# A change to a kernel

A Trainium2 kernel in Tile. Each change is traced through the code before it is run; then its result is given, and at the end why.

## The inputs

From the reference program:

~~~python
D_MODEL = 1024
BATCH = 1
SEQ = 512
DEPTH = 2
HEAD_DIM = 64
CHUNK = 64
FOX_HEADS = 4
FOX_BLOCK = 128
GLA_HEADS = 4
GLA_LOWRANK = 16
GLA_TAU = 16.0
RET_HEADS = 4
ROPE_THETA = 10000.0
SSD_HEADS = 8
SSD_GROUPS = 2
SSD_STATE = 64
SSD_CONV = 4
SSD_INNER = SSD_HEADS * HEAD_DIM
SSD_CONV_CH = SSD_INNER + 2 * SSD_GROUPS * SSD_STATE
FOX_W = FOX_HEADS * HEAD_DIM
GLA_W = GLA_HEADS * HEAD_DIM
RET_W = RET_HEADS * HEAD_DIM
N_BRANCH = 4
FFN_HIDDEN = ((8 * D_MODEL + 3 * 256 - 1) // (3 * 256)) * 256
NORM_EPS = 1e-6
IN_SPLITS = (FOX_W, FOX_W, FOX_W, FOX_HEADS,
             GLA_W, GLA_W, GLA_W, GLA_LOWRANK, GLA_W,
             RET_W, RET_W, RET_W, RET_W,
             SSD_INNER, SSD_CONV_CH, SSD_HEADS,
             N_BRANCH * D_MODEL)
N_IN = sum(IN_SPLITS)
kernel_name = 'hybrid_fox_gla_ret_ssd_trunk'
~~~

The reference program's inputs, by name, type and shape:

~~~text
x: float32 [1, 512, 1024]
positions: int32 [1, 512]
ln1: float32 [2, 1024]
ln2: float32 [2, 1024]
w_in: float32 [2, 1024, 8220]
fox_bf: float32 [2, 4]
fox_qn: float32 [2, 64]
fox_kn: float32 [2, 64]
gla_w2: float32 [2, 16, 256]
gla_b: float32 [2, 256]
gla_norm: float32 [2, 64]
ret_norm: float32 [2, 64]
ssd_conv_w: float32 [2, 4, 768]
ssd_conv_b: float32 [2, 768]
ssd_dt_bias: float32 [2, 8]
ssd_a_log: float32 [2, 8]
ssd_d: float32 [2, 8]
ssd_norm: float32 [2, 512]
w_up_a: float32 [2, 256, 1024]
w_up_b: float32 [2, 256, 1024]
w_up_c: float32 [2, 256, 1024]
w_up_d: float32 [2, 512, 1024]
w_out: float32 [2, 1024, 1024]
w_ffn_in: float32 [2, 1024, 5632]
w_ffn_out: float32 [2, 2816, 1024]
~~~

## The kernel

This version passes the check below. Parts that the changes do not touch are left out, as marked.

~~~python
import math
from contextlib import ExitStack
import numpy as np
import concourse.bass as bass
import concourse.tile as tile
from concourse import mybir
from concourse._compat import with_exitstack
F32 = mybir.dt.float32
F32R = mybir.dt.float32r
I32 = mybir.dt.int32
AF = mybir.ActivationFunctionType
ALU = mybir.AluOpType
AX = mybir.AxisListType
PSUM = bass.MemoryType.PSUM
P = 128
S = 512
D = 1024
KD = D // P
NB = S // P
FFN = 2816
NF = FFN // P
DEPTH = 2
NH = 4
EPS = 1e-6
BIG = -3.0e38
C_FQ, C_FK, C_FV, C_FF = 0, 256, 512, 768
C_GQ, C_GK, C_GV, C_GLR, C_GR = 772, 1028, 1284, 1540, 1556
C_RQ, C_RK, C_RV, C_RG = 1812, 2068, 2324, 2580
C_Z, C_X, C_DT, C_G = 2836, 3348, 4116, 4124
SLAB = 8
AHEAD = 2
WARM = 10
TILE = 5.2
LAG = 1
PACE = (4.5, 5.0, 5.0, 7.5)
WIDE = 256 + 28
PARTS = (6, 6, 6, 4)
PLAIN = 2
FRONT = 26 * 8 + 24 + 2 * 16 + 32 * 8 + 80 + 64 + 2 * PLAIN * KD
BLOCKS = FRONT + NF * KD
TOKEN = (10, 11, 12, 25, 26, 41, 42)
SLABS = DEPTH * BLOCKS // SLAB
HK = KD // 2
H = S // 2
QUADS = DEPTH * (NF - PLAIN) // 2 * 4
LOGG = np.log(1.0 - 2.0 ** (-5.0 - np.arange(NH, dtype=np.float64)))
def _const_parts():
    i = np.arange(P)
    same = (i[:, None] // 64) == (i[None, :] // 64)
# ... lines 50 to 62 left out
        for half in range(2):
# ... lines 64 to 67 left out
    one = np.ones((P, 1))
# ... lines 69 to 92 left out
def _layout(parts):
    off, at = {}, 0
    for n, w in parts:
        off[n] = (at, w)
        at += w
    return off, at
EXACT_OFF, EXACT_N = _layout([(n, a.shape[1]) for n, a in _const_parts()[0]])
CONST_OFF, CONST_N = _layout([(n, a.shape[1]) for n, a in _const_parts()[1]])
PAR_OFF, PAR_N = _layout([
# ... lines 102 to 104 left out
def _bits8(v):
    m, e = math.frexp(v)
    return math.ldexp(math.floor(m * 256) / 256, e)
def _two_pi_parts():
    r, out = 2 * math.pi, []
    for _ in range(3):
        c = _bits8(r)
        out.append(c)
        r -= c
    return out + [float(np.float32(r))]
@with_exitstack
def trunk(ctx: ExitStack, tc: tile.TileContext, keys, qkeys, xin, pos, wst, wsq, par, ext, cst, out):
    nc = tc.nc
    V, A, G, T = nc.vector, nc.scalar, nc.gpsimd, nc.tensor
    cp = ctx.enter_context(tc.tile_pool(name="cp", bufs=1))
    gap = [ctx.enter_context(tc.tile_pool(name="gap0", bufs=1))]
    wp = ctx.enter_context(tc.tile_pool(name="wp", bufs=3))
    gap.append(ctx.enter_context(tc.tile_pool(name="gap1", bufs=1)))
    bp = ctx.enter_context(tc.tile_pool(name="bp", bufs=1))
    np_ = ctx.enter_context(tc.tile_pool(name="np", bufs=4))
    sp = ctx.enter_context(tc.tile_pool(name="sp", bufs=3))
    pm = ctx.enter_context(tc.tile_pool(name="pm", bufs=4, space=PSUM))
    px = ctx.enter_context(tc.tile_pool(name="px", bufs=4, space=PSUM))
    uid = [0]
    def nm(s):
        uid[0] += 1
        return f"{s}{uid[0]}"
    def pad(pool, n):
        pool.tile([P, n // 4], F32, tag=nm("pad"), name=nm("pad"))
    def piece(tag, shift=0):
        t = wp.tile([P, SLAB * P + 64], F32R, tag=tag, name=nm(tag))
        return t[:, shift:shift + SLAB * P]
    pools = {}
    def phase(**bufs):
        if not pools:
            for g, n in zip(gap, (32, 256)):
                if n:
                    pad(g, n)
        st = ExitStack()
        pad(st.enter_context(tc.tile_pool(name=nm("gap"), bufs=1)), 128 if "fp" in bufs else 64)
        for n, b in bufs.items():
            pools[n] = st.enter_context(tc.tile_pool(name=nm(n), bufs=b, reuse_waits="tile"))
        return st
    def mixers():
        return phase(gp=2, vp=2, bd=1, tp=33)
    def TT(dtype=F32):
        return pools["tp"].tile([P, S], dtype, tag="t", name=nm("t"))
    def NT(dtype=F32):
        return np_.tile([P, S], dtype, tag="n", name=nm("n"))
    def FT(shape, dtype=F32):
        return pools["fp"].tile(shape, dtype, tag="f", name=nm("f"))
    def MM():
        return pm.tile([P, S], F32, tag="mm", name=nm("mm"))
    def MX():
        return px.tile([P, S], F32, tag="mx", name=nm("mx"))
    def SM(shape, tag, bufs=None):
        return sp.tile(shape, F32, tag=tag, name=nm(tag), bufs=bufs)
    def chunked(ap, n=NB):
        return ap.rearrange("p (c t) -> p c t", c=n)
    def mm(o, l, r, start, stop):
        T.matmul(o, lhsT=l, rhs=r, start=start, stop=stop, skip_group_check=True)
    def mm3(o, l, r, start, stop):
        (lh, ll), (rh, rl) = l, r
        mm(o, lh, rh, start, False)
        mm(o, lh, rl, False, False)
        mm(o, ll, rh, False, stop)
    def mm2(o, l, r, start, stop):
        pairs = [(a, r) for a in l] if isinstance(l, tuple) else [(l, b) for b in r]
        for i, (a, b) in enumerate(pairs):
            mm(o, a, b, start and i == 0, stop and i == 1)
    def split(src, hi, lo):
        seen["copy"] = A.copy(out=hi, in_=src)
        V.tensor_tensor(out=lo, in0=src, in1=hi.bitcast(F32), op=ALU.subtract)
        return hi, lo
    def split_tile(t):
        return split(t, TT(F32R), TT(F32R))
    def split_small(t, shape, tag):
        return split(t, sp.tile(shape, F32R, tag=tag + "h", name=nm(tag), bufs=1), sp.tile(shape, F32R, tag=tag + "l", name=nm(tag), bufs=1))
    seen = {"set": None, "last": None}
    def order(a, b):
        tc.add_manual_dep(a.ins, b.ins.name, mybir.DependencyInfo(mybir.DependencyClass.NoSync, mybir.DependencyReason.DATA), reason="table")
    def act(out, in_, func, **kw):
        want = {AF.Ln: "natural_log_exp_and_others", AF.Exp: "natural_log_exp_and_others", AF.Silu: "silu_and_others", AF.Sin: "silu_and_others", AF.Sigmoid: "sigmoid_and_others"}.get(func)
        pre = None
        if want and want != seen["set"]:
            pre = A.preload_act_table_set(want)
            if seen["last"] is not None:
                order(pre, seen["last"])
            seen["set"] = want
            seen["pre"] = pre
        i = A.activation(out=out, in_=in_, func=func, **kw)
        if want:
            order(i, seen["pre"])
            seen["last"] = i
        return i
    raw, ready = [], []
    cap = [SLABS]
    def load():
        n = len(raw)
        if n < SLABS:
            t = wp.tile([P, SLAB * P], F32, tag="wr", name=nm("wr"), bufs=2)
            for h in halves(n):
                nc.sync.dma_start(out=t[:, h], in_=wst[n][:, h])
            raw.append(t)
    def halves(n):
        cuts = (0, 4, 8) if n == 0 else (0, 8)
        return [slice(a * P, b * P) for a, b in zip(cuts, cuts[1:])]
    def convert():
        n = len(ready)
        if n < SLABS:
            far = n % (BLOCKS // SLAB) in TOKEN
            hi, lo = (piece("wh", 16), piece("wl", 48)) if far else (piece("wh"), piece("wl"))
            for h in halves(n):
                split(raw[n][:, h], hi[:, h], lo[:, h])
            ready.append((hi, lo))
            raw[n] = None
    def ahead(n):
        while len(ready) < min(SLABS, cap[0], n):
            if len(raw) == len(ready):
                load()
            convert()
    def block(*key, width=1):
        n = len(keys)
        if n % SLAB == 0:
            ahead(n // SLAB + AHEAD)
            if n // SLAB:
                ready[n // SLAB - 1] = None
        for i in range(width):
            keys.append(key[:-1] + (key[-1] + i * P,))
        i = n % SLAB
        hi, lo = ready[n // SLAB]
        sl = slice(i * P, (i + width) * P)
        return hi[:, sl], lo[:, sl]
    def wide(l, k):
        if k % 3 == 0:
            n = len(keys)
            assert n % SLAB == 0
            ahead(n // SLAB + AHEAD)
            keys.extend([("wide", l, k, 0)] * SLAB)
        hi, lo = ready[len(keys) // SLAB - 1]
        assert (len(keys) // SLAB - 1) % (BLOCKS // SLAB) in TOKEN
        sl = slice((k % 3) * WIDE, (k % 3 + 1) * WIDE)
        return hi[:, sl], lo[:, sl]
    scope = mixers()
    x = cp.tile([P, KD, S], F32, name="x")
    pr = cp.tile([P, DEPTH, PAR_N], F32, name="pr")
# ... lines 251 to 263 left out
    cs = cp.tile([P, CONST_N], F32, name="cs")
    cr = cp.tile([P, EXACT_N], F32R, name="cr")
    posi = []
    def fetch(out, in_):
        order(nc.sync.dma_start(out=out, in_=in_), behind)
    def constants():
        fetch(pr[:, 0, w:], par[:, 0, w:])
        for o in range(0, EXACT_N, S):
            n = min(S, EXACT_N - o)
            t = TT()
            fetch(t[:, :n], ext[:, o:o + n])
            G.tensor_copy(out=cr[:, o:o + n], in_=t[:, :n])
        fetch(cs, cst)
        posi.append(TT(I32))
        fetch(posi[0], pos)
        fetch(pr[:, 1:], par[:, 1:])
# ... lines 280 to 285 left out
    def C(n):
        o, w = CONST_OFF[n]
        return cs[:, o:o + w]
    def R(n):
        o, w = EXACT_OFF[n]
        return cr[:, o:o + w]
# ... lines 292 to 300 left out
    eps, one, hpi = C("eps"), C("one"), C("hpi")
    cosT = cp.tile([P, S], F32, name="cosT")
    sinT = cp.tile([P, S], F32, name="sinT")
    def rotary():
        ang = TT()
        V.tensor_copy(out=ang, in_=posi.pop())
        V.tensor_scalar(out=ang, in0=ang, scalar1=C("inv"), scalar2=None, op0=ALU.mult)
        n = TT()
        V.tensor_scalar(out=n, in0=ang, scalar1=1.0 / (2 * math.pi), scalar2=12582912.0, op0=ALU.mult, op1=ALU.add)
        V.tensor_scalar(out=n, in0=n, scalar1=-12582912.0, scalar2=None, op0=ALU.add)
        for c in _two_pi_parts():
            V.scalar_tensor_tensor(out=ang, in0=n, scalar=-c, in1=ang, op0=ALU.mult, op1=ALU.add)
        V.tensor_scalar(out=ang, in0=ang, scalar1=3.1415925, scalar2=-3.1415925, op0=ALU.min, op1=ALU.max)
# ... lines 314 to 316 left out
    def newton(r, total, width, a=None):
        a = TT() if a is None else a
        V.scalar_tensor_tensor(out=a, in0=total, scalar=width * EPS, in1=r, op0=ALU.add, op1=ALU.mult)
        V.scalar_tensor_tensor(out=a, in0=a, scalar=-0.5 / width, in1=r, op0=ALU.mult, op1=ALU.mult)
        V.scalar_tensor_tensor(out=r, in0=a, scalar=1.5, in1=r, op0=ALU.add, op1=ALU.mult)
    def rstd_of(total, width):
        r = NT()
        act(out=r, in_=total, func=AF.Ln, scale=1.0 / width, bias=eps)
        act(out=r, in_=r, func=AF.Exp, scale=-0.5)
        newton(r, total, width, NT())
        return r
    class Norm:
        def __init__(self, gain, shift=0):
            self.gain = gain
            self.hi, self.lo = (self.room(t, shift) for t in ("xh", "xl"))
            self.part = []
        def room(self, tag, shift):
            t = bp.tile([P, KD * S + P // 2], F32R, tag=tag, name=nm(tag))
            return t[:, shift:shift + KD * S].rearrange("p (k s) -> p k s", k=KD)
        def __getitem__(self, k):
            return self.hi[:, k], self.lo[:, k]
        def feed(self, k, squares=True):
            g = self.gain[:, k:k + 1]
            act(out=self.hi[:, k], in_=x[:, k], func=AF.Copy, scale=g)
            V.scalar_tensor_tensor(out=self.lo[:, k], in0=x[:, k], scalar=g, in1=self.hi[:, k].bitcast(F32), op0=ALU.mult, op1=ALU.subtract)
            if squares:
                self.square(k)
# ... lines 344 to 357 left out
        def rstd(self):
            ps = MM()
            mm2(ps, ones, split(self.sum, NT(F32R), NT(F32R)), True, True)
            self.r = rstd_of(ps, D)
        def turn(self):
            self.rt = SM([P, NB], "rt", 1)
            t = TT()
            V.tensor_tensor(out=chunked(t), in0=chunked(self.r), in1=ident.unsqueeze(1).broadcast_to([P, NB, P]), op=ALU.mult)
            V.tensor_reduce(out=self.rt, in_=chunked(t), axis=AX.X, op=ALU.add)
    def group(name, l, cols, src, nk, hook=None):
        ps = [MX() for _ in cols]
        for k in range(nk):
            if hook and k == 4:
                hook()
            for i, c in enumerate(cols):
                mm3(ps[i], block(name, l, k, c), src[k], k == 0, k == nk - 1)
        return ps
    def proj(name, l, c, src, nk):
        ps = MM()
        for k in range(nk):
            mm3(ps, block(name, l, k, c), src[k], k == 0, k == nk - 1)
        return ps
    def layer(l, n1, scope):
        sbd = pools["bd"].tile([P, 7, 2, P], F32, name=nm("sbd"))
        G.memset(sbd, 0.0)
        gp, vp = pools["gp"], pools["vp"]
        cap[0] = len(keys) // SLAB + FRONT // SLAB
        def PR(n):
            o, w = PAR_OFF[n]
            return pr[:, l, o:o + w]
        fill = []
        owed = [0.0]
        def pull(us):
            owed[0] += us
            while owed[0] > 0 and fill:
                cost, f = fill.pop(0)
                f()
                owed[0] -= cost
        def drain(gen, us):
            for want in gen:
                pull(us * (1 if want is None else want))
        def mix(a, b):
            n = max(len(a), len(b))
            return [t for i in range(n) for l_ in (a, b) for t in l_[i:i + 1]]
# ... lines 402 to 404 left out
        def conv(i, src):
            c = TT()
            V.tensor_scalar(out=c, in0=src, scalar1=cw[:, 18 + i:19 + i], scalar2=cb[:, i:i + 1], op0=ALU.mult, op1=ALU.add)
            for d in (1, 2, 3):
                kk = 3 - d
                V.scalar_tensor_tensor(out=c[:, d:], in0=src[:, :S - d], scalar=cw[:, kk * 6 + i:kk * 6 + i + 1], in1=c[:, d:], op0=ALU.mult, op1=ALU.add)
            act(out=c, in_=c, func=AF.Silu)
            xs[i] = c
        def scaled(ps, scale=None):
            t = TT()
            if scale is None:
                V.tensor_tensor(out=t, in0=ps, in1=n1.r, op=ALU.mult)
            else:
                V.scalar_tensor_tensor(out=t, in0=ps, scalar=scale, in1=n1.r, op0=ALU.mult, op1=ALU.mult)
            return t
        def first():
            for k in range(KD):
                n1.square(k, seen["copy"])
            constants()
# ... lines 424 to 434 left out
        def keep(dst, i, c, scale=None):
            def go():
                dst[i] = scaled(proj("w_in", l, c, n1, KD), scale)
            return TILE, go
        def tokmajor(dst, c, stacked=False):
            st = {}
            def go(half):
                def f():
                    if half == 0:
                        if not stacked:
                            dst.append(vp.tile([P, NB, 256], F32, tag="v", name=nm("v")))
# ... lines 446 to 469 left out
        gv = [vp.tile([P, NB, 256], F32, tag="v", name=nm("v"))]
# ... lines 471 to 478 left out
        for tb in range(NB):
# ... lines 480 to 484 left out
        V.tensor_tensor(out=v12, in0=v12, in1=sg, op=ALU.mult)
# ... lines 486 to 489 left out
        V.tensor_scalar(out=z12, in0=e12, scalar1=2.0, scalar2=None, op0=ALU.add)
        V.reciprocal(out=z12, in_=z12)
        V.tensor_tensor(out=z12, in0=z12, in1=e12, op=ALU.mult)
        V.tensor_tensor(out=e12, in0=z12, in1=z12, op=ALU.mult)
        acc = SM([P, NB, 12], "acc12", 1)
        V.tensor_scalar(out=acc, in0=e12, scalar1=2.0 / 17, scalar2=None, op0=ALU.mult)
        for d in (15, 13, 11, 9, 7, 5, 3):
            V.scalar_tensor_tensor(out=acc, in0=acc, scalar=2.0 / d, in1=e12, op0=ALU.add, op1=ALU.mult)
        V.scalar_tensor_tensor(out=acc, in0=acc, scalar=2.0, in1=z12, op0=ALU.add, op1=ALU.mult)
        s12 = SM([P, NB, 12], "s12", 1)
        V.scalar_tensor_tensor(out=s12, in0=v12, scalar=0.0, in1=acc, op0=ALU.max, op1=ALU.add)
        lf = SM([P, NB, 4], "lf", 1)
        V.tensor_scalar(out=lf, in0=s12[:, :, :4], scalar1=-1.0, scalar2=None, op0=ALU.mult)
        dt = s12[:, :, 4:]
        ea = SM([P, 8], "ea", 1)
        act(out=ea, in_=PR("alog"), func=AF.Exp)
        dta = SM([P, NB, 8], "dta", 1)
        V.scalar_tensor_tensor(out=dta, in0=dt, scalar=-1.0, in1=ea.unsqueeze(1).broadcast_to([P, NB, 8]), op0=ALU.mult, op1=ALU.mult)
        glrT = sp.tile([96, S], F32R, tag="glrT", name=nm("glrT"), bufs=1)
        G.memset(glrT.bitcast(F32), 1.0)
        w2 = sp.tile([96, 256], F32R, tag="w2", name=nm("w2"), bufs=1)
        A.copy(out=w2, in_=PR("w2")[:96])
        V.tensor_tensor(out=w2[64:], in0=PR("w2")[64:96], in1=w2[64:].bitcast(F32), op=ALU.subtract)
        ps = MX()
        for tb in range(NB):
            T.transpose(ps[:16, tb * P:(tb + 1) * P], glr[:, tb], ident)
        A.copy(out=glrT[:16], in_=ps[:16])
        V.tensor_tensor(out=glrT[32:48], in0=ps[:16], in1=glrT[:16].bitcast(F32), op=ALU.subtract)
        A.copy(out=glrT[64:80], in_=ps[:16])
        lfp = SM([P, NB, 4], "lfp", 1)
        V.memset(lfp[:, 0], 0.0)
        for tb in range(1, NB):
            V.tensor_tensor(out=lfp[:, tb], in0=lfp[:, tb - 1], in1=lf[:, tb - 1], op=ALU.add)
        dts = split_small(dta, [P, NB, 8], "dts")
        def stacked_rows(ps, n, blocks, low=None):
            t, r = TT(), TT(F32R)
            if n < 32:
                V.memset(t[:32], 0.0)
            V.tensor_tensor(out=chunked(t[:n]), in0=ps[:n, :P].unsqueeze(1).broadcast_to([n, NB, P]), in1=C(blocks)[:n].unsqueeze(2).broadcast_to([n, NB, P]), op=ALU.mult)
            if low is None:
                G.memset(r[64:].bitcast(F32), 0.0)
            else:
                G.tensor_copy(out=chunked(r[64:]), in_=C(low)[64:].unsqueeze(2).broadcast_to([64, NB, P]))
            A.copy(out=r[:32], in_=t[:32])
            V.tensor_tensor(out=r[32:64], in0=t[:32], in1=r[:32].bitcast(F32), op=ALU.subtract)
            return r
        def headnorm(pos_, gain, gates_, res):
            sq = []
            for po in pos_:
                t = TT()
                act(out=t, in_=po, func=AF.Square)
                sq.append(split_tile(t))
            yield
            pn, r = [], []
            for q in sq:
                ps = MX()
                mm2(ps, bones, q, True, True)
                pn.append(ps)
            yield
            for ps in pn:
                t = TT()
                act(out=t, in_=ps, func=AF.Ln, scale=1.0 / 64, bias=eps)
                r.append(t)
            for j, t in enumerate(r):
                act(out=t, in_=t, func=AF.Exp, scale=-0.5)
                newton(t, pn[j], 64)
                V.scalar_tensor_tensor(out=t, in0=pos_[j], scalar=gain, in1=t, op0=ALU.mult, op1=ALU.mult)
                V.tensor_tensor(out=t, in0=t, in1=gates_[j], op=ALU.mult)
                res[j] = split_tile(t)
        yd = [None] * 4
        def ssd():
            Bt, Ct = xs[4], xs[5]
            pw = MX()
            dflat = tuple(t.rearrange("p c h -> p (c h)") for t in dts)
            mm2(pw[:, :32], lst, dflat, True, True)
            mm2(pw[:, 32:64], ones, dflat, True, True)
            wend = SM([P, NB, 8], "wend", 1)
            act(out=wend.rearrange("p c h -> p (c h)"), in_=pw[:, :32], func=AF.Exp)
# ... lines 568 to 573 left out
            for c in range(NB):
                ts = slice(c * P, (c + 1) * P)
                for g in range(2):
                    gs = slice(64 * g, 64 * g + 64)
                    mm(pcb[g][:, ts], Bt[gs, ts], Ct[gs, ts], True, True)
            for ps in pcb:
                t = TT()
                V.tensor_tensor(out=chunked(t), in0=chunked(ps), in1=Uf.unsqueeze(1).broadcast_to([P, NB, P]), op=ALU.mult)
                cbm.append(t)
            yield
            ps = MX()
            for c in range(NB):
                T.transpose(ps[:, c * P:(c + 1) * P], Bt[:, c * P:(c + 1) * P], ident)
            btok = TT()
            A.copy(out=btok, in_=ps)
            ps = MX()
            mm(ps[:32, :P], dta.rearrange("p c h -> p (c h)"), Uf, True, True)
            rows = stacked_rows(ps, 32, "blk8")
            heads = stacked_rows(ps, 32, "blkc", "blkc")
            ch, cl = (sp.tile([32, P], F32R, tag=n, name=nm(n), bufs=1) for n in ("csh", "csl"))
            split(ps[:32, :P], ch, cl)
            pick = [TT(F32R), TT(F32R)]
            for n, t in enumerate(pick):
                part = selc[:, 4 * n:4 * n + 4]
                G.tensor_copy(out=chunked(t[:64]), in_=part[:64].bitcast(F32).unsqueeze(2).broadcast_to([64, NB, P]))
                for e, a, b in ((V, 64, ch), (G, 96, cl)):
                    e.tensor_tensor(out=chunked(t[a:a + 32]), in0=part[:32].bitcast(F32).unsqueeze(2).broadcast_to([32, NB, P]), in1=b.bitcast(F32).unsqueeze(1).broadcast_to([32, NB, P]), op=ALU.mult)
            sel = TT(F32R)
            G.tensor_copy(out=sel.rearrange("p (r g n) -> p r g n", r=4, g=2), in_=sel8.unsqueeze(3).broadcast_to([P, 4, 2, 64]))
            xdt, xdw = [], []
            for c in range(NB):
                ps = MX()
                for i in range(4):
                    T.transpose(ps[:, i * P:(i + 1) * P], xs[i][:, c * P:(c + 1) * P], ident)
                t = TT()
                V.tensor_tensor(out=chunked(t, 8), in0=chunked(ps, 8), in1=dt[:, c].unsqueeze(2).broadcast_to([P, 8, 64]), op=ALU.mult)
                xdt.append(t)
                if c < NB - 1:
                    w = TT()
                    G.tensor_tensor(out=chunked(w, 8), in0=chunked(t, 8), in1=wend[:, c].unsqueeze(2).broadcast_to([P, 8, 64]), op=ALU.mult)
                    xdw.append(w)
                if c % 2:
                    yield
            hst = [None] * NB
            hp = [TT(), TT()]
            prev = None
            for c in range(NB - 1):
                ps = MX()
                for g in range(2):
                    gs = slice(64 * g, 64 * g + 64)
                    mm(ps[gs, :256], btok[:, c * P + 64 * g:c * P + 64 * g + 64], xdw[c][:, g * 256:(g + 1) * 256], True, True)
                t = hp[c // 2][:, (c % 2) * 256:(c % 2 + 1) * 256]
                if prev is None:
                    V.tensor_copy(out=t, in_=ps[:, :256])
                else:
                    V.tensor_tensor(out=chunked(t, 4), in0=chunked(prev, 4), in1=dec[:, c].unsqueeze(2).broadcast_to([P, 4, 64]), op=ALU.mult)
                    V.tensor_tensor(out=t, in0=t, in1=ps[:, :256], op=ALU.add)
                prev = t
                hst[c + 1] = t
            ce = []
            for r in range(4):
                ps = MX()
                mm(ps[:, P:], sel[:, r * P:(r + 1) * P], rows[:, P:], True, True)
                t = TT()
                act(out=t[:, P:], in_=ps[:, P:], func=AF.Exp)
                G.tensor_tensor(out=t[:, P:], in0=t[:, P:], in1=Ct[:, P:], op=ALU.mult)
                ce.append(t)
                if r % 2:
                    yield
            for i in range(4):
                yd[i] = TT()
            def decays(hf, g):
                ms = []
                for cc in range(2):
                    c = 2 * hf + cc
                    ps = MX()
                    n = 2 * c + g
                    mm(ps, pick[n // 4][:, n % 4 * P:n % 4 * P + P], heads, True, True)
                    t = TT()
                    V.tensor_scalar(out=t, in0=ps, scalar1=0.0, scalar2=None, op0=ALU.min)
                    act(out=t, in_=t, func=AF.Exp)
                    V.tensor_tensor(out=chunked(t), in0=chunked(t), in1=cbm[g][:, c * P:(c + 1) * P].unsqueeze(1).broadcast_to([P, 4, P]), op=ALU.mult)
                    ms.append(t)
                return ms
            def output(hf, g, ms):
                gs = slice(64 * g, 64 * g + 64)
                po = MX()
                pv = po.rearrange("p (i c t) -> p i c t", i=2, c=2)
                cells = [(cc, ii, hh) for cc in range(2) for ii in range(2) for hh in range(2)]
                def out_of(cc, ii, hh):
                    return pv[64 * hh:64 * hh + 64, ii, cc]
                for cc, ii, hh in cells:
                    r = 2 * ii + hh
                    hd = 4 * g + r
                    mm(out_of(cc, ii, hh), xdt[2 * hf + cc][:, hd * 64:(hd + 1) * 64], ms[cc][:, r * P:(r + 1) * P], cc == 0 and ii == 0, False)
                cells = [x for x in cells if 2 * hf + x[0] > 0]
                for cc, ii, hh in cells:
                    r = 2 * ii + hh
                    c = 2 * hf + cc
                    mm(out_of(cc, ii, hh), hst[c][gs, r * 64:(r + 1) * 64], ce[r][gs, c * P:(c + 1) * P], False, (cc, ii) == cells[-1][:2])
                for ii in range(2):
                    i = 2 * g + ii
                    ts = slice(hf * 256, hf * 256 + 256)
                    V.scalar_tensor_tensor(out=yd[i][:, ts], in0=xs[i][:, ts], scalar=PR("dsk")[:, i:i + 1], in1=po[:, ii * 256:(ii + 1) * 256], op0=ALU.mult, op1=ALU.add)
            units = [(hf, g) for hf in range(2) for g in range(2)]
            ms = None
            for n in range(5):
                nxt = decays(*units[n]) if n < 4 else None
                yield
                if n:
                    output(*units[n - 1], ms)
                ms = nxt
            for i in range(4):
                G.tensor_tensor(out=yd[i], in0=yd[i], in1=sz[i], op=ALU.mult)
            yield
            tot = []
            for g in range(2):
                sq = []
                for ii in range(2):
                    t = TT()
                    act(out=t, in_=yd[2 * g + ii], func=AF.Square)
                    sq.append(t)
                V.tensor_tensor(out=sq[0], in0=sq[0], in1=sq[1], op=ALU.add)
                tot.append(split_tile(sq[0]))
            yield
            pn = []
            for g in range(2):
                ps = MX()
                mm2(ps, ones, tot[g], True, True)
                pn.append(ps)
            yield
            for g in range(2):
                r = rstd_of(pn[g], 256)
                for ii in range(2):
                    i = 2 * g + ii
                    V.scalar_tensor_tensor(out=yd[i], in0=yd[i], scalar=PR("sn")[:, i:i + 1], in1=r, op0=ALU.mult, op1=ALU.mult)
                    yd[i] = split_tile(yd[i])
        gq, gk = [None] * 2, [None] * 2
        gates = {}
        yb = [None] * 2
        def gla():
            la, pl = [], []
            for half in range(2):
                ps = MX()
                pv = ps.rearrange("p (c n) -> p c n", c=2)
                for b in range(2):
                    tb = 2 * half + b
                    mm(pv[:, b], glrT[:, tb * P:(tb + 1) * P], w2, True, True)
                pl.append(ps)
                t = TT()
                act(out=t, in_=ps, func=AF.Abs)
                la.append(t)
            for t in la:
                act(out=t, in_=t, func=AF.Exp, scale=-1.0)
            for h_, t in enumerate(la):
                act(out=t, in_=t, func=AF.Ln, bias=one)
                V.scalar_tensor_tensor(out=t, in0=pl[h_], scalar=0.0, in1=t, op0=ALU.min, op1=ALU.subtract)
                la[h_] = t
            yield 2
            qd, ki, ke, dcs = [], [], [], []
            for j in range(2):
                ps = MX()
                for tb in range(NB):
                    o = (tb % 2) * 256 + j * P
                    mm(ps[:, tb * P:(tb + 1) * P], la[tb // 2][:, o:o + P], ubd.bitcast(F32), True, True)
                e = TT()
                act(out=e, in_=ps, func=AF.Exp, scale=1.0 / 16)
# ... lines 741 to 751 left out
                G.tensor_tensor(out=e, in0=gk[j], in1=e, op=ALU.mult)
                qd.append(gq[j])
                ki.append(en)
                ke.append(e)
                dcs.append(dc)
            yield
            at = {}
            for j in range(2):
                pa = [MX(), MX()]
                for tb in range(NB):
                    ts = slice(tb * P, (tb + 1) * P)
                    for half in range(2):
                        hs = slice(64 * half, 64 * half + 64)
                        mm(pa[half][:, ts], ki[j][hs, ts], qd[j][hs, ts], True, True)
                for half, ps in enumerate(pa):
                    t = TT()
                    tv, pv = chunked(t), chunked(ps)
                    G.memset(tv[:64, :, 64:], 0.0)
                    A.copy(out=tv[:64, :, :64], in_=pv[:64, :, :64])
                    V.tensor_copy(out=tv[64:], in_=pv[64:])
                    G.affine_select(out=t, in_=t, pattern=[[0, NB], [1, P]], compare_op=ALU.is_ge, fill=0.0, base=0, channel_multiplier=-1)
                    at[j, half] = t
                yield
            kt = []
            for j in range(2):
                ps = MX()
                for tb in range(NB):
                    T.transpose(ps[:, tb * P:(tb + 1) * P], ke[j][:, tb * P:(tb + 1) * P], ident)
                t = TT()
                A.copy(out=t, in_=ps)
                kt.append(t)
            yield
            pk = [MX(), MX()]
            for par_ in range(2):
                rs = slice(64 * par_, 64 * par_ + 64)
                pv = pk[par_].rearrange("p (c j n) -> p c j n", c=NB, j=2)
                for tb in range(NB):
                    if par_ and tb == NB - 1:
                        continue
                    for j in range(2):
                        for half in range(2):
                            hd = 2 * j + half
                            mm(pv[64 * half:64 * half + 64, tb, j], kt[j][rs, tb * P + 64 * half:tb * P + 64 * half + 64], gv[0][rs, tb, hd * 64:(hd + 1) * 64], True, True)
            for n in range(7):
                pv = pk[n % 2].rearrange("p (c j n) -> p c j n", c=NB, j=2)[:, n // 2]
                for half in range(2):
                    hs = slice(64 * half, 64 * half + 64)
                    if n == 0:
                        V.tensor_copy(out=sbd[hs, 0, :, hs], in_=pv[hs])
                    else:
                        for j in range(2):
                            V.scalar_tensor_tensor(out=sbd[hs, n, j, hs], in0=sbd[hs, n - 1, j, hs], scalar=dcs[j][hs, n:n + 1], in1=pv[hs, j], op0=ALU.mult, op1=ALU.add)
            yield
            pos_ = [MX(), MX()]
            for j, po in enumerate(pos_):
                for tb in range(NB):
                    ts = slice(tb * P, (tb + 1) * P)
                    for half in range(2):
                        hd = 2 * j + half
                        mm(po[64 * half:64 * half + 64, ts], gv[0][:, tb, hd * 64:(hd + 1) * 64], at[j, half][:, ts], tb == 0, False)
            for j, po in enumerate(pos_):
                for n in range(1, 8):
                    cs_ = slice(n * 64, (n + 1) * 64)
                    for half in range(2):
                        hs = slice(64 * half, 64 * half + 64)
                        mm(po[hs, cs_], sbd[hs, n - 1, j, hs], qd[j][hs, cs_], False, n == 7)
            yield
            yield from headnorm(pos_, PR("gn"), gates["r"][:2], yb)
        rq, rk, rv = [None] * 2, [None] * 2, []
        yc = [None] * 2
        def ret():
            pp = []
            sr = [split_tile(t) for t in rq + rk]
            yield 0.8
            for t in sr:
                ps = MX()
                mm2(ps, perm, t, True, True)
                pp.append(ps)
            yield
            for ps, t in zip(pp, rq + rk):
                u = TT()
                V.tensor_tensor(out=u, in0=ps, in1=sinT, op=ALU.mult)
                G.tensor_tensor(out=t, in0=t, in1=cosT, op=ALU.mult)
                V.tensor_tensor(out=t, in0=t, in1=u, op=ALU.add)
            yield
            qd = []
            for j in range(2):
                t = TT()
                G.tensor_tensor(out=chunked(t), in0=chunked(rq[j]), in1=qdec[:, j].unsqueeze(1).broadcast_to([P, NB, P]), op=ALU.mult)
                qd.append(t)
            ms = {}
            for j in range(2):
                pa = [MX(), MX()]
                for tb in range(NB):
                    ts = slice(tb * P, (tb + 1) * P)
                    for half in range(2):
                        hs = slice(64 * half, 64 * half + 64)
                        mm(pa[half][:, ts], rk[j][hs, ts], rq[j][hs, ts], True, True)
                for half, ps in enumerate(pa):
                    t = TT()
                    V.tensor_tensor(out=chunked(t), in0=chunked(ps), in1=dret[:, 2 * j + half].unsqueeze(1).broadcast_to([P, NB, P]), op=ALU.mult)
                    ms[j, half] = t
                yield
            kt = []
            for j in range(2):
# ... lines 857 to 861 left out
                kt.append(t)
            yield
            ps = MX()
            pv = ps[:, :384].rearrange("p (c j n) -> p c j n", c=3, j=2)
            for c in range(3):
                for j in range(2):
# ... lines 868 to 895 left out
        def fox_squares():
            for t in fq + fk:
                u = TT()
                act(out=u, in_=t, func=AF.Square)
                fsq.append(split_tile(u))
        cq = SM([P, 16], "cq", 1)
        frows = []
        def fox_sums():
            ps = MX()
            mm(ps[:, :16], Uf, lf.rearrange("p c h -> p (c h)"), True, False)
            mm(ps[:, :16], ones.bitcast(F32), lfp.rearrange("p c h -> p (c h)"), False, True)
            V.tensor_copy(out=cq, in_=ps[:, :16])
        def fox_rows():
            ps = MX()
            T.transpose(ps[:16, :P], cq, ident)
            frows.append(stacked_rows(ps, 16, "blk4"))
        def fox():
# ... lines 913 to 950 left out
            def score(j, half, qb):
                hd = 2 * j + half
                hs = slice(64 * half, 64 * half + 64)
                W = (qb + 1) * P
# ... lines 955 to 967 left out
                return z
            def value(hd, runs, zs, po):
                ps, W = MX(), 0
                at = []
# ... lines 972 to 978 left out
                for (kb, q0), o in zip(runs, at):
# ... lines 980 to 984 left out
                    mm(po[:, cols], v, lo[:, o:o + n], False, kb >= 2 * (q0 // 2))
            def finish(hd, po, t):
                hs = slice(64 * (hd % 2), 64 * (hd % 2) + 64)
                u = TT()
                A.copy(out=u[:64], in_=po[64:])
                V.tensor_tensor(out=t[hs], in0=po[:64], in1=u[:64], op=ALU.add)
                if hd % 2:
                    ya[hd // 2] = split_tile(t)
# ... lines 993 to 1022 left out
        def silus(cols):
            tiles = []
            gates["r"] = tiles
            def go(i, c):
                def f():
                    tiles.append(scaled(proj("w_in", l, c, n1, KD)))
                    if i == len(cols) - 1:
                        for t in tiles:
                            act(out=t, in_=t, func=AF.Silu)
                return f
            return [(TILE, go(i, c)) for i, c in enumerate(cols)]
        def gate_quad(b, q):
            st = {}
            def go(i):
                def f():
                    if i == 0:
                        st["t"] = gp.tile([P, 4, S], F32, tag="g", name=nm("g"))
                        gates.setdefault(b, []).append(st["t"])
                    ps = proj("w_in", l, C_G + b * D + (4 * q + i) * P, n1, KD)
                    V.tensor_tensor(out=st["t"][:, i], in0=ps, in1=n1.r, op=ALU.mult)
                    if i == 3:
                        act(out=st["t"], in_=st["t"], func=AF.Sigmoid)
                return f
            return [(TILE, go(i)) for i in range(4)]
        def ups(b, ys_, name, quad, first, last):
            def go(d):
                def f():
# ... lines 1050 to 1063 left out
        def up_of(b, q):
            ys_, name = {0: (ya, "w_up_a"), 1: (yb, "w_up_b"), 2: (yc, "w_up_c"), 3: (yd, "w_up_d")}[b]
            return ups(b, ys_, name, q, b == 3, b == 0)
# ... lines 1067 to 1082 left out
        def resid(ps, d, norm):
            V.tensor_tensor(out=x[:, d], in0=ps, in1=x[:, d], op=ALU.add)
            if norm is not None:
                norm.feed(d)
        m = merged
        for i, ps in enumerate(group("w_out", l, [P * d for d in range(4)], m, KD)):
# ... lines 1089 to 1098 left out
        tb_ = {n: tuple(pools["tq"].tile([P, HK, H], F32R, tag=n + h, name=nm(n + h)) for h in "hl") for n in ("t1", "t2", "t3")}
# ... lines 1100 to 1112 left out
            def make(n, f):
                t = FT([P, HK, H])
                for i in range(2):
                    a, b = f(i)
                    V.tensor_tensor(out=t[:, 2 * i:2 * i + 2], in0=a, in1=b, op=ALU.subtract)
                split(t, *tb_[n])
                return t
# ... lines 1120 to 1123 left out
        RIGHT = {1: "b11", 2: "b21", 3: "b22", 4: "t4", 5: "t1", 6: "t2", 7: "t3"}
        LATE = (1, 2, 4)
        OF = {1: "11", 2: "12", 4: "22"}
        def strassen(units):
# ... lines 1128 to 1137 left out
            def load(u):
                for q, (dk, dm) in (("11", (0, 0)), ("12", (HK, 0)), ("21", (0, 1)), ("22", (HK, 1))):
                    if q == "22":
                        t = wp.tile([P, SLAB * P], F32, tag="wr", name=nm("wr"), bufs=2)
                    else:
                        t = pools["rp"].tile([P, SLAB * P], F32, tag="rq", name=nm("rq"))
                    j = len(qkeys) // SLAB
                    for base in (0, FFN):
                        qkeys.extend([("w_ffn_in", l, k + dk, base + (units[u] + dm) * P) for k in range(HK)])
                    nc.sync.dma_start(out=t, in_=wsq[j])
                    st[u][q] = t, j
            def sub(o, a, b, op=ALU.subtract):
                V.tensor_tensor(out=o, in0=a, in1=b, op=op)
                return o
            def LT():
                return pools["lp"].tile([P, SLAB * P], F32R, tag="l", name=nm("l"))
            def early(u, p):
                t, j = st[u][OF[p]]
                lo = piece("wl", 32)
                A.activation(out=lo, in_=t, func=AF.Copy, scale=-1.0)
                G.dma_start(out=lo, in_=wsq[j], accum_op=ALU.add)
                st[u]["lo", p] = lo
            def prep(u, p):
# ... lines 1161 to 1167 left out
                if p == 6:
                    s1 = wp.tile([P, SLAB * P], F32, tag="wr", name=nm("wr"), bufs=2)
# ... lines 1170 to 1181 left out
            def upto(what, n, f, want):
                while done_[what] < min(n, len(stream)):
                    u, p = stream[done_[what]]
                    done_[what] += 1
                    if want(p):
                        f(u, p)
            def begin(i):
                if i < 0:
                    if not done_["early"]:
                        load(0)
                    upto("early", -i, early, lambda p: p in LATE)
                    return
                upto("prep", i + 3, prep, lambda p: True)
                upto("early", i + 6, early, lambda p: p in LATE)
            def product(u, p):
                s = st[u]
                hi, lo = s.pop(p)
                if p in (1, 2, 5):
                    s["abc"[(1, 2, 5).index(p)]] = [MM(), MM()] if p == 1 else [MX(), MX()]
                bank = s["b" if p == 2 else "c" if p in (3, 5) else "a"]
                rh, rl = tb_[RIGHT[p]]
                for g in range(2):
                    for k in range(HK):
                        sl = slice((HK * g + k) * P, (HK * g + k + 1) * P)
                        mm3(bank[g][:, :H], (hi[:, sl], lo[:, sl]), (rh[:, k], rl[:, k]), p in (1, 2, 5) and k == 0, k == HK - 1)
            def collect(u, p, have):
                s = st[u]
                left, right = slice(0, H), slice(H, S)
                def copy(n):
                    for g in range(2):
                        s[n, g] = pools["ep"].tile([P, H], F32, tag="e", name=nm("e"))
                        A.copy(out=s[n, g], in_=s["a"][g][:, :H])
                def plus(n, bank, i, cols):
                    for g in range(2):
                        V.tensor_tensor(out=s["t"][g][:, i, cols], in0=s[bank][g][:, :H], in1=s.pop((n, g)), op=ALU.add)
# ... lines 1217 to 1230 left out
            def run():
                for i, (u, p) in enumerate(stream):
                    begin(i)
                    if i >= len(stream) - 2:
                        ahead(len(keys) // SLAB + AHEAD - len(stream) + 1 + i)
                    product(u, p)
                    collect(u, p, None)
                assert done_["prep"] == len(stream)
            return begin, run
        acts = []
        def swiglu(a, u):
            V.tensor_tensor(out=a, in0=a, in1=n2.r.unsqueeze(1).broadcast_to([P, 2, S]), op=ALU.mult)
            act(out=a, in_=a, func=AF.Silu)
            V.tensor_tensor(out=a, in0=a, in1=u, op=ALU.mult)
            hi, lo = split(a, FT([P, 2, S], F32R), FT([P, 2, S], F32R))
            acts.extend((hi[:, i], lo[:, i]) for i in range(2))
        def ready_for(n):
            m = PLAIN if n == 0 else sum(PARTS[:n])
            return strassen(list(range(m, sum(PARTS[:n + 1]), 2)))
        nn = None
        begin, run = ready_for(0)
        def hook():
            sums()
            begin(-2)
# ... lines 1255 to 1261 left out
        V.tensor_tensor(out=a, in0=a, in1=u, op=ALU.mult)
# ... lines 1263 to 1272 left out
            def done(ps, d):
                t = FT([P, 2, S])[:, 0]
                V.tensor_tensor(out=t, in0=ps, in1=n2.r, op=ALU.mult)
                V.tensor_tensor(out=x[:, d], in0=x[:, d], in1=t, op=ALU.add)
                if end and not last:
                    nn.feed(d)
                elif end:
                    nc.sync.dma_start(out=out[:, d], in_=x[:, d])
# ... lines 1281 to 1319 left out
def _params(inp):
    f = np.float32
    par = np.zeros((P, DEPTH, PAR_N), f)
    def put(l, n, a):
        o, w = PAR_OFF[n]
        par[:a.shape[0], l, o:o + w] = a
    def col(v):
        return v.reshape(-1, P).T
    for l in range(DEPTH):
        put(l, "ln1", col(inp["ln1"][l]))
        put(l, "ln2", col(inp["ln2"][l]))
        for n, s in (("fqn", "fox_qn"), ("fkn", "fox_kn"), ("gn", "gla_norm"), ("rn", "ret_norm")):
            put(l, n, np.tile(inp[s][l], 2)[:, None])
# ... lines 1333 to 1343 left out
def kernel(**inputs):
# ... lines 1345 to 1352 left out
    aps = {n: nc.dram_tensor(f"in_{n}_dram", list(s), t, kind="ExternalInput").ap() for n, (s, t) in shapes.items()}
    out = nc.dram_tensor("out_0_dram", [P, KD, S], F32, kind="ExternalOutput").ap()
# ... lines 1355 to 1381 left out
~~~

## The check

Each version is built for the chip and then run in the instruction-level simulator with its race detector on. The run must end, and the outputs must be finite and agree with the reference within bounds. A version can fail by a data race, a semaphore race, a deadlock, NaN or inf, wrong values, a read of memory that it has not written, or a refusal by the build. The simulator fills memory that was never written with NaN and refuses most reads of bytes that still belong to an earlier tile. Tile gives a tile its slot at its first write; tiles of one tag take their slots in the order in which the code first writes them, while other ready work may be reordered; a deadlock over slots is found when the kernel is built. The race detector takes semaphore waits and drains, with what follows from them, as order. Queue order serves between TensorE's matmuls and transposes, except in the row-tile case below; on another engine it does not order a compute instruction's write after an earlier compute instruction's read, whatever the distance. It also counts as data races, when nothing orders them, two engines on one PSUM bank and 32-partition quadrant, reads included; two matmuls from different row tiles of one tiling mode into one bank and quadrant; and two Pool instructions in which different Q7 cores both read or both write the same 16 partitions, the cores being counted from each operand's start partition. A wait on an engine's compute instruction covers its earlier compute instructions. Most reads of SBUF or PSUM bytes last written under another tensor's name are refused, padding included.

## Change 1, to the kernel above

~~~diff
--- before.py
+++ after.py
@@ -533,7 +533,9 @@
             A.copy(out=r[:32], in_=t[:32])
             V.tensor_tensor(out=r[32:64], in0=t[:32], in1=r[:32].bitcast(F32), op=ALU.subtract)
             return r
-        def headnorm(pos_, gain, gates_, res):
+        def cells(t):
+            return t.rearrange("p (j c t) -> p j c t", j=2, c=NB)
+        def headnorm(pos_, gain, gates_, res, parity=False):
             sq = []
             for po in pos_:
                 t = TT()
@@ -554,6 +556,13 @@
                 act(out=t, in_=t, func=AF.Exp, scale=-0.5)
                 newton(t, pn[j], 64)
                 V.scalar_tensor_tensor(out=t, in0=pos_[j], scalar=gain, in1=t, op0=ALU.mult, op1=ALU.mult)
+                if parity:
+                    for i in range(2):
+                        g = gates_[i].rearrange("p (c n t) -> p c n t", c=NB, n=2)[:, :, j]
+                        V.tensor_tensor(out=g, in0=cells(t)[:, i], in1=g, op=ALU.mult)
+                        if j:
+                            res[i] = split_tile(gates_[i])
+                    continue
                 V.tensor_tensor(out=t, in0=t, in1=gates_[j], op=ALU.mult)
                 res[j] = split_tile(t)
         yd = [None] * 4
@@ -655,22 +664,29 @@
                     V.tensor_tensor(out=chunked(t), in0=chunked(t), in1=cbm[g][:, c * P:(c + 1) * P].unsqueeze(1).broadcast_to([P, 4, P]), op=ALU.mult)
                     ms.append(t)
                 return ms
+            po_ = []
             def output(hf, g, ms):
-                gs = slice(64 * g, 64 * g + 64)
-                po = MX()
-                pv = po.rearrange("p (i c t) -> p i c t", i=2, c=2)
-                cells = [(cc, ii, hh) for cc in range(2) for ii in range(2) for hh in range(2)]
-                def out_of(cc, ii, hh):
-                    return pv[64 * hh:64 * hh + 64, ii, cc]
-                for cc, ii, hh in cells:
-                    r = 2 * ii + hh
-                    hd = 4 * g + r
-                    mm(out_of(cc, ii, hh), xdt[2 * hf + cc][:, hd * 64:(hd + 1) * 64], ms[cc][:, r * P:(r + 1) * P], cc == 0 and ii == 0, False)
-                cells = [x for x in cells if 2 * hf + x[0] > 0]
-                for cc, ii, hh in cells:
-                    r = 2 * ii + hh
-                    c = 2 * hf + cc
-                    mm(out_of(cc, ii, hh), hst[c][gs, r * 64:(r + 1) * 64], ce[r][gs, c * P:(c + 1) * P], False, (cc, ii) == cells[-1][:2])
+                def out_of(g, cc, ii, hh):
+                    return po_[g].rearrange("p (i c t) -> p i c t", i=2, c=2)[64 * hh:64 * hh + 64, ii, cc]
+                if g == 0:
+                    po_[:] = [MX(), MX()]
+                    first = True
+                    for cc in range(2):
+                        c = 2 * hf + cc
+                        for ii in range(2) if c else ():
+                            for hh in range(2):
+                                r = 2 * ii + hh
+                                for gg in range(2):
+                                    gs = slice(64 * gg, 64 * gg + 64)
+                                    mm(out_of(gg, cc, ii, hh), hst[c][gs, r * 64:(r + 1) * 64], ce[r][gs, c * P:(c + 1) * P], first, False)
+                            first = False
+                po = po_[g]
+                for cc in range(2):
+                    for ii in range(2):
+                        for hh in range(2):
+                            r = 2 * ii + hh
+                            hd = 4 * g + r
+                            mm(out_of(g, cc, ii, hh), xdt[2 * hf + cc][:, hd * 64:(hd + 1) * 64], ms[cc][:, r * P:(r + 1) * P], False, cc == 1 and ii == 1)
                 for ii in range(2):
                     i = 2 * g + ii
                     ts = slice(hf * 256, hf * 256 + 256)
@@ -755,23 +771,24 @@
                 ke.append(e)
                 dcs.append(dc)
             yield
-            at = {}
+            pa = [MX(), MX()]
             for j in range(2):
-                pa = [MX(), MX()]
                 for tb in range(NB):
-                    ts = slice(tb * P, (tb + 1) * P)
-                    for half in range(2):
-                        hs = slice(64 * half, 64 * half + 64)
-                        mm(pa[half][:, ts], ki[j][hs, ts], qd[j][hs, ts], True, True)
-                for half, ps in enumerate(pa):
-                    t = TT()
-                    tv, pv = chunked(t), chunked(ps)
-                    G.memset(tv[:64, :, 64:], 0.0)
-                    A.copy(out=tv[:64, :, :64], in_=pv[:64, :, :64])
-                    V.tensor_copy(out=tv[64:], in_=pv[64:])
-                    G.affine_select(out=t, in_=t, pattern=[[0, NB], [1, P]], compare_op=ALU.is_ge, fill=0.0, base=0, channel_multiplier=-1)
-                    at[j, half] = t
-                yield
+                    for par_ in range(2):
+                        rs = slice(64 * par_, 64 * par_ + 64)
+                        ts = slice(tb * P + 64 * par_, tb * P + 64 * par_ + 64)
+                        for half in range(2):
+                            hs = slice(64 * half, 64 * half + 64)
+                            mm(cells(pa[half])[rs, j, tb], ki[j][hs, ts], qd[j][hs, ts], True, True)
+            at = []
+            for half, ps in enumerate(pa):
+                t = TT()
+                (A.copy if half else V.tensor_copy)(out=t, in_=ps)
+                for par_ in range(2):
+                    u = t[64 * par_:64 * par_ + 64]
+                    G.affine_select(out=u, in_=u, pattern=[[0, 8], [1, 64]], compare_op=ALU.is_ge, fill=0.0, base=0, channel_multiplier=-1)
+                at.append(cells(t))
+            yield
             kt = []
             for j in range(2):
                 ps = MX()
@@ -782,13 +799,11 @@
                 kt.append(t)
             yield
             pk = [MX(), MX()]
-            for par_ in range(2):
-                rs = slice(64 * par_, 64 * par_ + 64)
-                pv = pk[par_].rearrange("p (c j n) -> p c j n", c=NB, j=2)
-                for tb in range(NB):
-                    if par_ and tb == NB - 1:
-                        continue
-                    for j in range(2):
+            for tb in range(NB):
+                for j in range(2):
+                    for par_ in range(2 if tb < NB - 1 else 1):
+                        rs = slice(64 * par_, 64 * par_ + 64)
+                        pv = pk[par_].rearrange("p (c j n) -> p c j n", c=NB, j=2)
                         for half in range(2):
                             hd = 2 * j + half
                             mm(pv[64 * half:64 * half + 64, tb, j], kt[j][rs, tb * P + 64 * half:tb * P + 64 * half + 64], gv[0][rs, tb, hd * 64:(hd + 1) * 64], True, True)
@@ -801,22 +816,23 @@
                     else:
                         for j in range(2):
                             V.scalar_tensor_tensor(out=sbd[hs, n, j, hs], in0=sbd[hs, n - 1, j, hs], scalar=dcs[j][hs, n:n + 1], in1=pv[hs, j], op0=ALU.mult, op1=ALU.add)
-            yield
+            yield 2
             pos_ = [MX(), MX()]
-            for j, po in enumerate(pos_):
+            for j in range(2):
                 for tb in range(NB):
-                    ts = slice(tb * P, (tb + 1) * P)
-                    for half in range(2):
-                        hd = 2 * j + half
-                        mm(po[64 * half:64 * half + 64, ts], gv[0][:, tb, hd * 64:(hd + 1) * 64], at[j, half][:, ts], tb == 0, False)
-            for j, po in enumerate(pos_):
-                for n in range(1, 8):
-                    cs_ = slice(n * 64, (n + 1) * 64)
+                    for par_ in range(2):
+                        rs = slice(64 * par_, 64 * par_ + 64)
+                        for half in range(2):
+                            hd = 2 * j + half
+                            mm(cells(pos_[par_])[64 * half:64 * half + 64, j, tb], gv[0][rs, tb, hd * 64:(hd + 1) * 64], at[half][rs, j, tb], j == 0 and tb == 0, False)
+            for n in range(1, 8):
+                cs_ = slice(n * 64, (n + 1) * 64)
+                for j in range(2):
                     for half in range(2):
                         hs = slice(64 * half, 64 * half + 64)
-                        mm(po[hs, cs_], sbd[hs, n - 1, j, hs], qd[j][hs, cs_], False, n == 7)
-            yield
-            yield from headnorm(pos_, PR("gn"), gates["r"][:2], yb)
+                        mm(cells(pos_[n % 2])[hs, j, n // 2], sbd[hs, n - 1, j, hs], qd[j][hs, cs_], False, j == 1 and n > 5)
+            yield
+            yield from headnorm(pos_, PR("gn"), gates["r"][:2], yb, True)
         rq, rk, rv = [None] * 2, [None] * 2, []
         yc = [None] * 2
         def ret():
~~~

### Trace

1. The diff, hunk by hunk.
 - `cells(t)` is a new view of a [128,512] tile: (j=2, c=4, t=64).
 - `headnorm` gains `parity`. With it, each `t` multiplies into strided views of `gates_[i]`, and both splits come at j=1.
 - `ssd.output` takes two `mx` banks `po_` at g=0, issues the state matmuls for both g first, then the `xdt` matmuls for g.
 - `gla` scores use two `pa` banks in all, 64×64 blocks, two SBUF tiles `at`, and `affine_select` on half tiles.
 - The `pk` loops are reordered over the same two banks.
 - The `gla` output uses `pos_` banks by chunk parity, with K=64 products from `at` and then K=64 products from `sbd`. One yield becomes `yield 2`, and one yield of the score loop goes.

2. `headnorm` shapes. `gates_[i].rearrange("p (c n t) -> p c n t", c=NB, n=2)[:, :, j]` is [128,4,64], and `cells(t)[:, i]` is [128,4,64]. Tile j holds the chunks of parity j for both head pairs, so block (i, tb) of tile j meets gate columns tb*128 + 64*j. That is the right place. The write is in place on exactly the same elements. `split_tile(gates_[i])` runs at j=1, after both parities of that i are written. Only VectorE and SBUF are involved, and two SBUF inputs both start at partition 0.

3. `ssd.output`, start flags. hf=0: cc=0 gives c=0 and an empty `ii` range. `first = False` stands inside the `ii` loop, so `first` stays True. cc=1, ii=0 then issues four matmuls with start: (hh, gg) in {0,1}², each on its own bank (gg) and partition half (hh). Each clears its own bank × two quadrants once. ii=1 runs without start, finds the bits clear and overwrites. The `xdt` matmuls follow without start: cc=0 columns have clear bits and overwrite, cc=1 columns add. hf=1: c=2 starts at ii=0, c=3 follows, and every `xdt` product adds. The values come out as before.

4. `ssd.output`, row tiles. The state product reads `hst[c][gs,...]` at rows 64*gg and writes `po_[gg]`: row tile 0 only in bank `po_[0]`, row tile 64 only in bank `po_[1]`. The `xdt` products have K=128, so they are not another row tile of the 64-row mode. This hunk keeps the row tiles on separate banks.

5. `ssd.output`, slots. Is there a slot cycle on the four `mx` banks? `po_[1]` lives from output(hf,0) to output(hf,1). Between them the printed code takes at most two `decays` banks, each released after its `tensor_scalar`. Slots come from a free pool, so three banks rotate beside `po_[1]`. The bodies of `ups` are not printed, so what the fill pulls from `mx` is not counted. No cycle shows in the printed lines.

6. `gla` scores. `mm(cells(pa[half])[rs, j, tb], ki[j][hs, ts], qd[j][hs, ts], True, True)`: K=64 at rows 64*half, M=64, N=64. First trip j=0, tb=0, par_=0: half 0 goes to `pa[0]` partitions 0–63 columns 0–63, half 1 to `pa[1]`. Last trip j=1, tb=3, par_=1: partitions 64–127, columns 448–511. Row tile 0 writes only `pa[0]`, row tile 64 only `pa[1]`. The 16 blocks of a bank cover all 128×512 words, so the whole-tile copies read nothing unwritten. Start on every matmul clears bits, not data, and nothing accumulates here.

7. Mask. `u = t[64 * par_:64 * par_ + 64]`, pattern [[0,8],[1,64]], multiplier -1: with the channel counted from the operand's start, it keeps query ≥ key inside a 64-chunk. The Trainium skill does not say from where this instruction counts its channel, so an absolute count, which would spoil the upper half, cannot be excluded. On cores: the two selects cover disjoint partitions. Their input comes from ACT or DVE, and their reader is TensorE, so the slot's next writer follows a TensorE wait. Among these selects no Pool pair overlaps without an order.

8. `pk` reorder. `kt[j][rs,...]` and `gv[0][rs,...]` use rows 64*par_ and write `pk[par_]`. Row tile and bank still go together. Chunk 7 is skipped as before (tb=3, par_=1).

9. Yields. The old code gave 1+1 at the scores, 1 after `kt`, 1 after `pk`, 1 after `pos_`; the new one gives 1, 1, 2, 1. The sums agree before `gates["r"][:2]` is evaluated, so the same fill tasks have run by then. `keys` records the slab order, whatever it is.

10. `gla` output, first loop. `mm(cells(pos_[par_])[64 * half:64 * half + 64, j, tb], gv[0][rs, tb, ...], at[half][rs, j, tb], j == 0 and tb == 0, False)`. K=64 at rows 64*par_. Bank `pos_[0]` gets row tile 0 on all four quadrants, and bank `pos_[1]` gets row tile 64 on all four. Starts: four, one per bank and partition half. The last trip, j=1, tb=3, par_=1, writes `pos_[1]` partitions 0–63 and then 64–127, columns 448–511, both from rows 64–127.

11. `gla` output, second loop. `mm(cells(pos_[n % 2])[hs, j, n // 2], sbd[hs, n - 1, j, hs], qd[j][hs, cs_], False, ...)`. The row tile is now `half`, and the bank is n % 2.
 - n=1, j=0, half=0: rows 0–63 write `pos_[1]` partitions 0–63. Those quadrants were last written from rows 64–127 two matmuls earlier.
 - n=1, half=1: rows 64–127 onto `pos_[1]` partitions 64–127, the same row tile as before.
 - n=2, half=1: rows 64–127 write `pos_[0]` partitions 64–127, which step 10 wrote from rows 0–63.
 - n=7, half=0: again rows 0–63 into `pos_[1]` partitions 0–63.
 Both loops are K=64, M=64, so it is one tiling mode with different row tiles in one bank and quadrant. These also add to the sums left there.

12. Does anything order the two loops? No yield stands between them. The state products wait for VectorE's `sbd` writes, but those wait only on `pk`, `dcs` and earlier `sbd`, all upstream of the `pos_` products. Such a wait covers TensorE's work up to `pk`, not the first loop. The first reader of `pos_` is `headnorm`'s Square, after both loops. The PSUM page of the Trainium skill says different row tiles may not access one bank at the same time and leaves the synchronisation to software. Between two TensorE instructions Tile gives queue order alone, which does not suffice across row tiles.

13. Why this is new. The removed code used `gv[0][:, tb, ...]` and `at[j, half][:, ts]`, K=128, for the first loop: one full-height tile, followed by K=64 state products. The only 64-row products on a quadrant of `po` came from `hs` onto partitions `hs`, so each quadrant saw one row tile of that mode. Cutting K to 64 by `rs` breaks that for `pos_[1]` lower and `pos_[0]` upper partitions.

14. Weighing. The algebra of the chunk split holds, and the `ssd`, `pa` and `pk` hunks pair row tile with bank. The `pos_` accumulation does not, and the clash arises in each layer with nothing to order it. The mask's channel origin (step 7) is a lesser doubt, a matter of wrong values found only at the end. The forecast is a data race on the `pos_` banks between matmuls of different row tiles.

Verdict before the run: it fails with a data race (chance of passing: 14 in 100).

### Result

The version failed with a data race.

~~~text
PsumBankConflict: PSUM bank conflict (core 0): PE WRITE(mx332_1934) and the earlier PE WRITE(mx332_1934) both use PSUM bank 5, partitions 0-31, and nothing orders them: the earlier instruction is PE instruction #1078 and engine PE is only synchronized with PE instructions through #999. PSUM collision: two Tensor Engine matmuls from different row tiles (stationary operands at SBUF partitions 64 and 0, tiling mode 64x64) write the same PSUM bank quadrant (partitions 0-63 and 0-63) without ordering. The PE array runs different row tiles of one tiling mode concurrently; on trn2 this is NRT error 1004 (PSUM_COLLISION) at 4 or more fp32 columns per matmul and silently wrong sums at 1-2 columns.
Prior Instruction I-1965 :  PE Matmult out=[dt.float32@mx332_1934_set+448:[[512, 64], [1, 64]]] in=[dt.float32@t306_1724_set+33216:[[512, 64], [1, 64]], dt.float32@v97_593_set+66432:[[1024, 64], [1, 64]]] start_tensor_calc=False stop_tensor_calc=False tile_size=(64, 64) tile_position=(64, 0) 
Current Instruction I-1967 :  PE Matmult wait:S[DVE_49]>=214 out=[dt.float32@mx332_1934_set:[[512, 64], [1, 64]]] in=[dt.float32@t138_832_set+64:[[512, 64], [1, 64]], dt.float32@sbd24_162_set:[[1792, 64], [1, 64]]] start_tensor_calc=False stop_tensor_calc=False tile_size=(64, 64) tile_position=(0, 0) 
~~~

## Trying a fix

Step 11 found it: `I-1965`, row 64, is step 10's last write to `mx332_1934`, `pos_[1]`; `I-1967`, row 0, is n=1, j=0, half=0. Keeping K=64 in the first loop, a repair can make the block-diagonal `sbd` products full height, since its other blocks stay zero.

~~~diff
--- before.py
+++ after.py
@@ -829,7 +829,5 @@
                 cs_ = slice(n * 64, (n + 1) * 64)
                 for j in range(2):
-                    for half in range(2):
-                        hs = slice(64 * half, 64 * half + 64)
-                        mm(cells(pos_[n % 2])[hs, j, n // 2], sbd[hs, n - 1, j, hs], qd[j][hs, cs_], False, j == 1 and n > 5)
+                    mm(cells(pos_[n % 2])[:, j, n // 2], sbd[:, n - 1, j], qd[j][:, cs_], False, j == 1 and n > 5)
             yield
             yield from headnorm(pos_, PR("gn"), gates["r"][:2], yb, True)
~~~

Each `pos_` bank then sees one row tile of the 64-row mode, followed by 128-row products. `G.memset(sbd, 0.0)` zeroes the off-diagonal blocks and every later write stays on the diagonal, so the extra terms add zero. Both halves' bits are set on those columns, so the products add. No tile or slot changes. The remaining doubts are the mask's channel origin and the parity `headnorm`, whose values the stopped run never compared; both look sound. Chance of passing: 86 in 100.

The patched version passed the check.

The pass confirms that full-height state products clear the reported pair and that the values agree. The patched version was not run on a chip. It cures the fault without added order and keeps the K=64 first loop; it gives up the two separate 64-row state products, and half of each full product's stationary operand is zeros. "step 10's last write" is false: `I-1965` is the last with half=0, and the half=1 product follows. No other printed place needs mending.

## Why change 1 failed

The rule that decides the case is in the PSUM page of the Trainium skill: different row tiles may not write one PSUM bank at the same time, and software has to keep them apart. Before the change, the full-height first loop left only rows `hs` on partitions `hs` as 64-row products. On a chip the pair could do harm if the two overlap in time, since each product has 64 columns; the pair was not run there.

The trace in hindsight. Steps 11 and 12 decided it, and both hold. Step 2 has a false statement: its "Only VectorE and SBUF are involved" follows `split_tile(gates_[i])`, and `split` begins with `A.copy`, which is ScalarE; the conclusion stands. Step 5 rested partly on the left-out `ups`. The patched version keeps the `mx` use and the half-tile `affine_select`, so the pass settles the slot doubt of step 5 and the channel-origin doubt of step 7 for the simulator.

To carry over, when a contraction is cut from 128 to 64 rows, list for each PSUM bank and quadrant the stationary start row and tiling mode of every matmul that writes there, accumulating or not; two different 64-row tiles of one tiling mode there need an order between them, such as a wait that covers the earlier one or an explicit drain, or else separate banks or quadrants, the same start row, or one of the two made a full-height product, as in the repair.
